# A change to a kernel

A Trainium2 kernel in Tile for eight cores. Each change is traced through the code before it is run; then its result is given, and at the end why.

## The inputs

From the reference program:

~~~python
D_MODEL = 1024
BATCH = 1
SEQ = 512
DEPTH = 2
DN_HEADS = 4
DN_HEAD_DIM = 128
DN_WIDTH = DN_HEADS * DN_HEAD_DIM
DN_CONV = 4
DN_CHUNK = 64
SWA_HEADS = 8
SWA_HEAD_DIM = 64
SWA_WIDTH = SWA_HEADS * SWA_HEAD_DIM
DILATED_CONFIGS = ((128, 1), (512, 4), (2048, 16))
ATTN_BLOCK = 128
ROPE_THETA = 500000.0
ROPE_DIM = SWA_HEAD_DIM // 4
D_MIX = DN_WIDTH + SWA_WIDTH
IN_SPLITS = (3 * DN_WIDTH, DN_WIDTH, DN_HEADS, DN_HEADS, SWA_WIDTH, SWA_WIDTH, SWA_WIDTH)
IN_WIDTH = sum(IN_SPLITS)
D_FF = 2816
FFN_CONV = 3
NORM_EPS = 1e-6
kernel_name = "hymba_style_deltanet_dilated_swa_convglu"
_drawn_inputs = setup_float32
def setup_float32(seed: int = 0) -> dict:
    key = jax.random.key(0)
    ks = jax.random.split(key, 16)
    f32 = jnp.float32
    def normal(k, shape, scale):
        return jax.random.normal(k, shape, f32) * scale
    def gain(k, shape):
        return 1.0 + 0.02 * jax.random.normal(k, shape, f32)
    x = normal(ks[0], (BATCH, SEQ, D_MODEL), 1.0)
    pre_mix_norm = gain(ks[1], (DEPTH, D_MODEL))
    w_in = normal(ks[2], (DEPTH, D_MODEL, IN_WIDTH), D_MODEL ** -0.5)
    dn_conv = normal(ks[3], (DEPTH, DN_CONV, 3 * DN_WIDTH), DN_CONV ** -0.5)
    dn_a_log = jnp.log(jax.random.uniform(ks[4], (DEPTH, DN_HEADS), f32, 1.0, 16.0))
    dt = jnp.exp(jax.random.uniform(ks[5], (DEPTH, DN_HEADS), f32, math.log(1e-3), math.log(1e-1)))
    dn_dt_bias = dt + jnp.log(-jnp.expm1(-dt))
    dn_out_norm = gain(ks[6], (DEPTH, DN_HEAD_DIM))
    w_out = normal(ks[7], (DEPTH, D_MIX, D_MODEL), D_MIX ** -0.5)
    post_mix_norm = gain(ks[8], (DEPTH, D_MODEL))
    pre_ffn_norm = gain(ks[9], (DEPTH, D_MODEL))
    ffn_up = normal(ks[10], (DEPTH, D_MODEL, 2 * D_FF), D_MODEL ** -0.5)
    ffn_conv = normal(ks[11], (DEPTH, FFN_CONV, 2 * D_FF), FFN_CONV ** -0.5)
    ffn_conv_bias = normal(ks[12], (DEPTH, 2 * D_FF), 0.02)
    ffn_down = normal(ks[13], (DEPTH, D_FF, D_MODEL), D_FF ** -0.5)
    post_ffn_norm = gain(ks[14], (DEPTH, D_MODEL))
    return {"x": x, "pre_mix_norm": pre_mix_norm, "w_in": w_in, "dn_conv": dn_conv,
            "dn_a_log": dn_a_log, "dn_dt_bias": dn_dt_bias, "dn_out_norm": dn_out_norm,
            "w_out": w_out, "post_mix_norm": post_mix_norm, "pre_ffn_norm": pre_ffn_norm,
            "ffn_up": ffn_up, "ffn_conv": ffn_conv, "ffn_conv_bias": ffn_conv_bias,
            "ffn_down": ffn_down, "post_ffn_norm": post_ffn_norm}
def setup_float32(seed=0):
    import zlib
    import numpy as np
    out = dict(_drawn_inputs(seed))
    spreads = {}
    factors = {'post_ffn_norm': 3.162}
    for name, (base, spread) in spreads.items():
        noise = np.random.default_rng([zlib.crc32(name.encode()), seed]).standard_normal(out[name].shape)
        drawn = base * np.exp(spread * noise) if base else spread * noise
        out[name] = __import__('jax').numpy.asarray(drawn.astype(out[name].dtype))
    for name, factor in factors.items():
        out[name] = (out[name] * factor).astype(out[name].dtype)
    return out
def setup_inputs():
    return {k: jnp.asarray(v).astype(jnp.bfloat16) for k, v in setup_float32(0).items()}
~~~

## The kernel

This version passes the check below. Parts that the changes do not touch are left out, as marked.

~~~python
import numpy as np
import ml_dtypes
import concourse.bass as bass
from concourse import mybir
BF = mybir.dt.bfloat16
F32 = mybir.dt.float32
ALU = mybir.AluOpType
ACT = mybir.ActivationFunctionType
# ... lines 9 to 15 stand in the diff
def input_shard_spec():
    return {"x": (None, MESH, None), "ffn_down": (None, MESH, None)}
def _consts():
    i = np.arange(128)
    ident = np.eye(128)
# ... lines 21 to 24 left out
    incl_t = (i[:, None] <= i[None, :]).astype(np.float32)
# ... lines 26 to 32 left out
    pos = np.arange(512, dtype=np.float64)
# ... lines 34 to 46 left out
    mult = ((d >= 0) & (d <= 128)).astype(int) + ((d >= 0) & (d % 4 == 0)) + ((d >= 0) & (d % 16 == 0))
    bias = np.where(mult > 0, 8.0 * np.log(np.maximum(mult, 1)), -240000.0)
# ... lines 49 to 52 left out
    return tobf(ident), tobf(c1), tobf(c2), f32(c3), f32(cf)
def kernel(tc, ins, outs):
    nc = tc.nc
    c0n, c1n, c2n, c3n, cfn = _consts()
    pools = [tc.sbuf_pool(name="cst", bufs=1), tc.sbuf_pool(name="wk", bufs=1), tc.sbuf_pool(name="sm", bufs=1),
             tc.psum_pool(name="ps", bufs=2)]
    cst, wkp, smp, psp = [p.__enter__() for p in pools]
# ... lines 60 to 66 stand in the diff
            tag = tag or alias.get(name, name)
            return wkp.tile(shape, dt, name=name, tag=tag, bufs=4 if tag in ("ge", "cv") else 2 if tag in two else 1)
    def sm(w, name, dt=F32):
        return smp.tile([128, w], dt, name=name, tag=name, bufs=1)
    def ps(tag, shape, dt=F32, name="ps"):
        return psp.tile(shape, dt, name=name, tag=tag)
    def bc(ap, shape):
        return ap.to_broadcast(shape)
    def dep(inst, on):
        tc.add_manual_dep(inst.ins, on.ins.name, mybir.DependencyInfo(mybir.DependencyClass.Sync, mybir.DependencyReason.DATA), reason="load pacing")
        return inst
    V, T, G = nc.vector, nc.tensor, nc.gpsimd
# ... lines 79 to 89 left out
    A.dma_start = staticmethod(nc.scalar.dma_start)
    def nosync(inst, names):
        for n in names:
            tc.add_manual_dep(inst.ins, n, mybir.DependencyInfo(mybir.DependencyClass.NoSync, mybir.DependencyReason.DATA), reason="table order")
# ... lines 94 to 100 left out
    if True:
        man = manual()
        A.preload_act_table_set(NLE)
# ... lines 104 to 109 stand in the diff
        norms = ("pre_mix_norm", "post_mix_norm", "pre_ffn_norm", "post_ffn_norm")
        def load_norm(n):
            A.dma_start(out=nrm_n[16 * n:16 * n + 16, :], in_=ins[norms[n]].rearrange("l (k p) -> (l k) p", p=128))
# ... lines 113 to 115 left out
        ident = c0[:]
        pid = nc.sync.partition_id()
        h = nc.sync.snap(pid // 2)
        h128 = nc.sync.snap(h * 128)
# ... lines 120 to 127 stand in the diff
            w = w_in[l]
            src = win[l].rearrange("(k p) c -> p k c", p=128)
            def seg(off, width, dcol, stride=None):
                if stride:
                    i = nc.sync.dma_start(out=w[:, :, dcol:dcol + 2 * width], in_=src[:, :, bass.ds(off, stride + 1)][:, :, 0:stride + 1:stride])
                else:
                    i = nc.sync.dma_start(out=w[:, :, dcol:dcol + width], in_=src[:, :, bass.ds(off, width)])
                if on is not None:
                    dep(i, on)
            if part != 1:
                seg(h128 + 512, 128, KK)
                seg(h + 2048, 1, KBA)
                seg(h + 2052, 1, KBA + 1)
                seg(p64 + 3080, 64, KBV)
            if part != 0:
                seg(p64 + 2056, 64, KBQ)
                seg(p64 + 2568, 64, KBK)
                if l == 0:
# ... lines 146 to 163 stand in the diff
        c1 = cst.tile(list(c1n.shape), BF, name="c1")
        c2 = cst.tile(list(c2n.shape), BF, name="c2")
        cf = cst.tile(list(cfn.shape), F32, name="cf")
        triu, mgt = cf[:, 0:128], cf[:, 128:256]
        perm = c1[:, 0:128]
        incl_t = c1[:, 128:256]
        strict = c1[:, 256:384]
        negmt = [c1[:, 384 + 128 * j:512 + 128 * j] for j in range(len(LEVELS))]
        cosT, sinT = c2[:, 0:512], c2[:, 512:1024]
        c3 = cst.tile(list(c3n.shape), F32, name="c3")
        w_out = [cst.tile([128, 8, 1024], BF, name=f"w_out{l}") for l in range(2)]
# ... lines 175 to 183 stand in the diff
                dep(nc.sync.dma_start(out=w_up[l][:, :, g, :], in_=src[:, :, bass.ds(pf352 + g * DFF, FL)]), on)
            dep(nc.sync.dma_start(out=w_dn[l][:, 0:2, :], in_=ins["ffn_down"][l, 0:256, :].rearrange("(k p) m -> p k m", p=128)), on)
            dep(nc.sync.dma_start(out=w_dn[l][0:96, 2, :], in_=ins["ffn_down"][l, 256:352, :]), on)
        def const(val, dt, name, w=128):
            t = cst.tile([128, w], dt, name=name)
            V.memset(t[:], val)
            return t
        ones_d = const(1.0 / 1024, BF, "ones_d")
# ... lines 192 to 204 stand in the diff
            t = cst.tile([128, rows], F32, name=name)
            V.tensor_copy(t[0:width, :], p[0:width, :])
            return t
        def norm_w(n, l):
            return nrm[:, 16 * n + 8 * l:16 * n + 8 * l + 8]
        def rms_rstd(src):
            sq = wk.tile([128, 8, 64], BF, "sq")
            A.activation(sq[:], src, ACT.Square)
            p = ps("g", [128, 64])
            for k in range(8):
                T.matmul(p[:], lhsT=ones_d[:], rhs=sq[:, k, :], start=(k == 0), stop=(k == 7))
            r = wk.tile([128, 64], F32, "rstd")
            A.activation(r[:], p[:], ACT.Ln, bias=eps6[:])
# ... lines 218 to 228 stand in the diff
                T.matmul(p[:], lhsT=ident, rhs=warm_src[:], start=True, stop=True)
        def send(xw, r, tag, nwarm):
            hT = []
            for q in range(4):
                ho = wk.tile([128, 2, 64], BF, f"ho{q}")
                lasth = V.tensor_tensor(ho[:], xw[:, 2 * q:2 * q + 2, :], bc(r[:].unsqueeze(1), [128, 2, 64]), ALU.mult)
                hT.append(gather(ho[:], tag, q))
# ... lines 236 to 238 left out
        class Rms:
# ... lines 240 to 244 left out
            def add(self, q):
# ... lines 246 to 252 left out
        class PostNorm:
            def __init__(self, yps, w):
                self.y, self.w, self.rms = yps, w, Rms()
                self.yw = wk.tile([128, 8, 64], F32, "yw")
# ... lines 257 to 259 left out
            def finish(self, xT, wpre, tag, nwarm):
                r = self.rms.rstd()
                warm(nwarm)
                yr = wk.tile([128, 8, 64], F32, "yw")
# ... lines 264 to 275 left out
                xw = wk.tile([128, 8, 64], F32, "xw")
                V.tensor_tensor(xw[:], xn[:], bc(wpre.unsqueeze(2), [128, 8, 64]), ALU.mult)
                r2 = rms2.rstd()
                hT, _ = send(xw, r2, tag, 9)
                return xn, hT
        px = ps("X", [128, 8, 64], BF)
# ... lines 282 to 285 left out
        xw = wk.tile([128, 8, 64], F32, "xw")
        V.tensor_tensor(xw[:], px[:], bc(norm_w(0, 0).unsqueeze(2), [128, 8, 64]), ALU.mult)
        V.tensor_copy(xT[:], px[:])
        hT, lasth = send(xw, rms_rstd(px[:]), "m0", 8)
        load_win(0, 1, lasth)
        fb_n = cst.tile([16, 384], BF, name="fb_n")
        V.memset(fb_n[:], 0.0)
        fcv = ins["ffn_conv"].rearrange("l j c -> (l j) c")
        fbi = ins["ffn_conv_bias"]
        nc.sync.dma_start(out=fb_n[0:6, 0:FL], in_=fcv[:, bass.ds(pf352, FL)])
        nc.sync.dma_start(out=fb_n[6:12, 0:FL], in_=fcv[:, bass.ds(pf352 + DFF, FL)])
        nc.sync.dma_start(out=fb_n[12:14, 0:FL], in_=fbi[:, bass.ds(pf352, FL)])
# ... lines 298 to 305 stand in the diff
        V.tensor_scalar(negea[:], negea[:], -1.0, None, ALU.mult)
        V.tensor_copy(dtb[:], ab[:, 1, :])
        dcd = {}
        def build_dcd(l):
            for s in (1, 0, 2):
                d = cst.tile([128, 4, 128], BF, name=f"dcd{l}{s}")
# ... lines 312 to 317 left out
        def build_fcd(l):
            for g in range(2):
                d = cst.tile([128, 3, 128], BF, name=f"fcd{l}{g}")
                for j in range(3):
                    c = g * 6 + l * 3 + j
                    V.tensor_scalar(d[0:96, j, 0:96], ident[0:96, 0:96], fbp[2][0:96, c:c + 1], None, ALU.mult)
                fcd[l, g] = d
# ... lines 325 to 334 stand in the diff
                for k in ks:
# ... lines 336 to 354 stand in the diff
            pre1 = A.preload_act_table_set(EXPT)
            done(man)
            iss = tc.issue_after(pre1.ins)
# ... lines 358 to 556 stand in the diff
            T.matmul(prot[:], lhsT=perm, rhs=bqk[:], start=True, stop=True)
            rc = wk.tile([128, 512], BF, "rc")
            nosync(V.tensor_tensor(rc[:], bqk[:], cosT, ALU.mult), [hold])
            rs = wk.tile([128, 512], BF, "rs")
            V.tensor_tensor(rs[:], prot[:], sinT, ALU.mult)
            qr = wk.tile([64, 512], BF, "qr")
# ... lines 563 to 569 stand in the diff
                n = 128 * (t + 1)
                pss = ps("g", [128, 512], name="pss")
                T.matmul(pss[:, 0:n], lhsT=qr[:, 128 * t:128 * t + 128], rhs=kr[:, 0:n], start=True, stop=True)
                Sb = wk.tile([128, 512], F32, "Sb")
                mx = sm(1, f"mx{t}")
                V.tensor_tensor_reduce(Sb[:, 0:n], pss[:, 0:n], c3[:, offs[t]:offs[t] + n], 1.0, -1e30, ALU.add, ALU.max, mx[:])
# ... lines 576 to 582 left out
            def at_b(t):
                n = 128 * (t + 1)
                pPT = ps("g", [128, 512], BF, name="pPT")
                for kb in range(t + 1):
                    T.transpose(pPT[:, 128 * kb:128 * kb + 128], Pn[t][:, 128 * kb:128 * kb + 128], ident)
                PT = wk.tile([128, 512], BF, "PT")
# ... lines 589 to 629 stand in the diff
            pn.rms.add(3)
            xT, hF = pn.finish(xT, norm_w(2, l), f"f{l}", 5)
            A.preload_act_table_set(GELU)
            if l == 0:
                fbp.extend(param_t(fb_n[:, 128 * i:128 * i + 128], 16, 128, f"fbp{i}") for i in range(3))
# ... lines 635 to 638 left out
            def upm(i, gg, ks):
                if ks[0] == 0:
# ... lines 641 to 647 stand in the diff
            def tap(i, gg, j):
                return fbp[i][0:fw[i], gg * 6 + l * 3 + j:gg * 6 + l * 3 + j + 1]
            def uconv_a(i, gg):
                w = fw[i]
                cv = wk.tile([128, 512], F32, "cv")
                A.activation(cv[0:w, :], pu[i, gg][0:w, :], ACT.Identity, bias=fbp[i][0:w, 12 + 2 * gg + l:13 + 2 * gg + l], scale=tap(i, gg, 2))
                cvo[i, gg] = cv
            def uconv_v(i, gg):
                w, p, cv = fw[i], pu[i, gg], cvo[i, gg]
# ... lines 657 to 664 left out
            def uconv_pe(i, gg):
                up = xps["kq"[gg]]
                A.copy(up[0:fw[i], 3:515], pu[i, gg][0:fw[i], :])
                return up
            def uconv_mm(i, gg, up):
                w = fw[i]
                pc = ps("V", [128, 512], name="pcv")
# ... lines 672 to 720 left out
            at = wk.tile([128, 512], BF, "act2")
# ... lines 722 to 726 left out
            py2 = [ps("X", [128, 2, 64], name="py2") for i in range(4)]
            pn = PostNorm(py2, norm_w(3, l))
            drs = []
            def rsum(mp):
# ... lines 731 to 737 stand in the diff
                    cp("AV"[mi], ds[:, :, mi, :], pds[m][:].rearrange("p (s t) -> p s t", s=8))
                dr = cst.tile([128, 8, 128], BF, name=f"drcv{mp}_{l}", tag=f"drcv{mp}")
                with tc.collective(replica_groups=G8, shared_outs=[dr[:]], sems=1, stream=f"rs{l}{mp}") as cc:
                    inc = cc.remote_dma_broadcast_einops(dr[:], ds[:].rearrange("p s m t -> p s (m t)"), remote_sem=cc.sems[0],
                                                         rearrange="R p S f -> S p R f")
                    cc.wait_inc(cc.sems[0], inc, acquire=[dr[:]])
# ... lines 744 to 756 left out
            xT, hT = pn.finish(xT, norm_w(0, 1), "m1" if l == 0 else None, 5)
# ... lines 758 to 765 left out
        with tc.collective(replica_groups=G8, shared_outs=[fin[:]], sems=1, stream="fin") as cc:
            inc = cc.remote_dma_broadcast_einops(fin[:], fo[:], remote_sem=cc.sems[0], repeat="R p f -> S p R f")
            cc.wait_inc(cc.sems[0], inc, acquire=[fin[:]])
# ... lines 769 to 772 left out
~~~

## The check

Each version is built for the chip and then run in the instruction-level simulator with its race detector on. The run must end, and the outputs must be finite and agree with the reference within bounds. A version can fail by a data race, a semaphore race, a deadlock, NaN or inf, wrong values, a read of memory that it has not written, or a refusal by the build. The simulator fills memory that was never written with NaN and refuses most reads of bytes that still belong to an earlier tile. Tile gives a tile its slot at its first write; tiles of one tag take their slots in the order in which the code first writes them, while other ready work may be reordered; a deadlock over slots is found when the kernel is built.

## Change 1, to the kernel above

~~~diff
--- before.py
+++ after.py
@@ -9,7 +9,8 @@
 G8 = [list(range(8))]
 EPS = 1e-6
 MESH = ("core_a", "core_b", "hbm")
-KQ, KK, KV, KZ, KBQ, KBK, KBV, KBA, WC = 0, 128, 256, 384, 448, 512, 576, 640, 642
+KQ, KK, KV, KZ, KBQ, KBK, KBV, KBA, WC = 0, 128, 256, 384, 512, 576, 640, 704, 706
+TW = 259
 DFF = 2816
 FL = 352
 LEVELS = [1, 2, 4, 8, 16, 32, 64]
@@ -60,7 +61,7 @@
     E = mybir.EngineType
     two = {"xT", "S", "P", "PT", "up", "Sb", "yw", "cv"}
     two |= {f"{n}{g}" for n in "XU" for g in range(2)}
-    alias = {"ktok": "k2", "qt0": "lm0", "xw": "yw", "th": "cv", "ro": "yw", "og": "yw", "act0": "gtD", "act1": "vb", "act2": "nek", "xp_q": "up", "xp_k": "up", "xp_v": "up"}
+    alias = {"ktok": "k2", "qt0": "lm0", "xw": "yw", "th": "cv", "ro": "yw", "og": "yw", }
     class wk:
         @staticmethod
         def tile(shape, dt, name, tag=None):
@@ -104,6 +105,7 @@
         x_own = cst.tile([64, 1024], BF, name="x_own")
         nc.sync.dma_start(out=x_own[:], in_=ins["x"][0])
         c0d, c1d, c2d, c3d, cfd = (nc.inline_tensor(a, name=n) for a, n in ((c0n, "c0"), (c1n, "c1"), (c2n, "c2"), (c3n, "c3"), (cfn, "cf")))
+        csd = nc.inline_tensor(np.concatenate([np.zeros((1, 128)), np.ones((1, 128))]).astype(np.float32), name="cs")
         c0 = cst.tile(list(c0n.shape), BF, name="c0")
         A.dma_start(out=c0[:], in_=c0d[:, :])
         nrm_n = cst.tile([64, 128], BF, name="nrm_n")
@@ -120,8 +122,14 @@
         p64 = nc.sync.snap(pid * 64)
         pf352 = nc.sync.snap(pid * FL)
         half = nc.sync.snap(pid % 2)
-        oth = nc.sync.snap(h128 + (half * -64 + 64))
-        hf = nc.sync.snap(half * 64)
+        pe_pid = nc.tensor.partition_id()
+        pe_win = nc.tensor.snap(pe_pid % 2 * 256 + 1)
+        pe_own = nc.tensor.snap(pe_pid // 4)
+        pe_st = nc.tensor.snap(pe_pid // 2 * 2)
+        v_pid = nc.vector.partition_id()
+        v_half2 = nc.vector.snap(v_pid % 2 * 2)
+        v_half4 = nc.vector.snap(v_pid % 2 * 4)
+        a_half64 = nc.scalar.snap(nc.scalar.partition_id() % 2 * 64)
         win = ins["w_in"]
         w_in = [cst.tile([128, 8, WC], BF, name=f"w_in{l}") for l in range(2)]
         def load_win(l, part, on=None):
@@ -146,18 +154,18 @@
                     dep(nc.sync.dma_start(out=cf[:], in_=cfd[:, :]), on)
                     dep(nc.sync.dma_start(out=c1[:], in_=c1d[:, :]), on)
                 seg(h128, 128, KQ)
-                seg(p64 + 1024, 64, KV)
-                seg(oth + 1024, 64, KV + 64)
-                seg(p64 + 1536, 64, KZ)
+                seg(h128 + 1024, 128, KV)
+                seg(h128 + 1536, 128, KZ)
         load_win(0, 0)
         cv_n = cst.tile([8, 3, 128], BF, name="cv_n")
         dcv = ins["dn_conv"].rearrange("l j c -> (l j) c")
         nc.sync.dma_start(out=cv_n[:, 0, :], in_=dcv[:, bass.ds(h128, 128)])
         nc.sync.dma_start(out=cv_n[:, 1, :], in_=dcv[:, bass.ds(h128 + 512, 128)])
-        nc.sync.dma_start(out=cv_n[:, 2, 0:64], in_=dcv[:, bass.ds(p64 + 1024, 64)])
-        nc.sync.dma_start(out=cv_n[:, 2, 64:128], in_=dcv[:, bass.ds(oth + 1024, 64)])
-        on_n = cst.tile([2, 64], BF, name="on_n")
-        nc.sync.dma_start(out=on_n[:], in_=ins["dn_out_norm"][:, bass.ds(hf, 64)])
+        nc.sync.dma_start(out=cv_n[:, 2, :], in_=dcv[:, bass.ds(h128 + 1024, 128)])
+        on_n = cst.tile([2, 128], BF, name="on_n")
+        nc.sync.dma_start(out=on_n[:], in_=ins["dn_out_norm"][:, :])
+        hmask = cst.tile([128, 1], F32, name="hmask")
+        nc.sync.dma_start(out=hmask[:], in_=csd[bass.ds(half, 1), :].rearrange("o p -> p o"))
         ab = cst.tile([128, 2, 2], BF, name="ab")
         for j, nm in enumerate(("dn_a_log", "dn_dt_bias")):
             nc.sync.dma_start(out=ab[:, j, :], in_=ins[nm][:, bass.ds(h, 1)].rearrange("l o -> o l").partition_broadcast(128))
@@ -175,9 +183,7 @@
         w_up = [cst.tile([128, 8, 2, FL], BF, name=f"w_up{l}") for l in range(2)]
         w_dn = [cst.tile([128, 3, 1024], BF, name=f"w_dn{l}") for l in range(2)]
         def load_out(l, on):
-            for hh in range(2):
-                dep(nc.sync.dma_start(out=w_out[l][64 * hh:64 * hh + 64, :, :],
-                                      in_=ins["w_out"][l, 512 * hh:512 * hh + 512, :].rearrange("(r p) m -> p r m", p=64)), on)
+            dep(nc.sync.dma_start(out=w_out[l][:], in_=ins["w_out"][l].rearrange("(r p) m -> p r m", p=128)), on)
         def load_ffn(l, on):
             src = ins["ffn_up"][l].rearrange("(k p) c -> p k c", p=128)
             for g in range(2):
@@ -192,13 +198,19 @@
         ones_1 = const(1.0, BF, "ones_1")
         ones_h = const(1.0 / 128, BF, "ones_h")
         ones_f = const(1.0, F32, "ones_f")
-        xps = {n: cst.tile([128, 515], BF, name="xp" + n) for n in "kqv"}
-        for n in "kqv":
+        xps = {n: cst.tile([128, 515], BF, name="xp" + n) for n in "kq"}
+        for n in "kq":
             V.memset(xps[n][:, 0:3], 0.0)
+        hTs = [cst.tile([128, 2, 516], BF, name=f"hT{q}") for q in range(4)]
+        for q in range(4):
+            V.memset(hTs[q][:, :, 0:4], 0.0)
+        msgd = const(0.0, BF, "msgd", 512)
+        vtok = cst.tile([128, 4, 128], BF, name="vtok")
+        V.memset(vtok[:], 0.0)
         warm_src = const(0.0, BF, "warm_src", 512)
         eps6 = const(EPS, F32, "eps6", 1)
         epsq = const(128 * EPS * EPS, F32, "epsq", 1)
-        halfp = const(0.5, F32, "halfp", 4)
+        halfp = const(0.5, F32, "halfp", 2)
         def param_t(src, rows, width, name):
             p = ps("g", [128, rows], BF, name="pt")
             T.transpose(p[0:width, :], src, ident[0:rows, 0:rows])
@@ -218,11 +230,11 @@
             A.activation(r[:], r[:], ACT.Exp, scale=-0.5)
             return r
         def gather(ho, tag, q):
-            ev = cst.tile([128, 2, 8, 64], BF, name=f"hT{tag}{q}", tag=f"hT{q}")
-            with tc.collective(replica_groups=G8, shared_outs=[ev[:]], sems=1, stream=f"ag{tag}{q}") as cc:
-                inc = cc.remote_dma_broadcast_einops(ev[:], ho, remote_sem=cc.sems[0], repeat="R p k t -> S p k R t")
-                cc.wait_inc(cc.sems[0], inc, acquire=[ev[:]])
-            return ev
+            ev = hTs[q][:, :, 4:516].rearrange("p k (r t) -> p k r t", r=8)
+            with tc.collective(replica_groups=G8, shared_outs=[ev], sems=1, stream=f"ag{tag}{q}") as cc:
+                inc = cc.remote_dma_broadcast_einops(ev, ho, remote_sem=cc.sems[0], repeat="R p k t -> S p k R t")
+                cc.wait_inc(cc.sems[0], inc, acquire=[ev])
+            return hTs[q]
         def warm(n):
             p = ps("g", [128, 512], name="warm")
             for i in range(n):
@@ -298,8 +310,8 @@
         nc.sync.dma_start(out=fb_n[14:16, 0:FL], in_=fbi[:, bass.ds(pf352 + DFF, FL)])
         dep(nc.sync.dma_start(out=c2[:], in_=c2d[:, :]), lasth)
         cvp = [param_t(cv_n[:, s, :], 8, 128, f"cvp{s}") for s in range(3)]
-        onp = param_t(on_n[:], 2, 64, "onp")
-        V.tensor_scalar(onp[0:64, :], onp[0:64, :], 0.5, None, ALU.mult)
+        onp = param_t(on_n[:], 2, 128, "onp")
+        V.tensor_scalar(onp[:], onp[:], 0.5, None, ALU.mult)
         negea = cst.tile([128, 2], F32, name="negea")
         dtb = cst.tile([128, 2], F32, name="dtb")
         A.activation(negea[:], ab[:, 0, :], ACT.Exp)
@@ -325,10 +337,15 @@
         for l in range(2):
             W = w_in[l]
             def h_(k, lo=0, n=512):
-                return hT[k // 2][:].rearrange("p k r t -> p k (r t)")[:, k % 2, lo:lo + n]
-            def proj(pp, c, wd, ks):
+                return hT[k // 2][:, k % 2, 4 + lo:4 + lo + n]
+            def hw_(k):
+                return hT[k // 2][:, k % 2, bass.ds(pe_win, TW)]
+            def projb(pp, ks):
                 for k in ks:
-                    i = T.matmul(pp[0:wd, :], lhsT=W[:, k, c:c + wd], rhs=h_(k), start=(k == 0), stop=(k == 7))
+                    T.matmul(pp[:], lhsT=W[:, k, KBQ:KBQ + 128], rhs=h_(k), start=(k == 0), stop=(k == 7))
+            def proj(pp, c, ks):
+                for k in ks:
+                    i = T.matmul(pp[:], lhsT=W[:, k, c:c + 128], rhs=hw_(k), start=(k == 0), stop=(k == 7))
                 return i
             pt = ps("V", [128, 4, 66], name="ptok")
             def projt(ks):
@@ -336,19 +353,21 @@
                     for t in range(4):
                         T.matmul(pt[:, t, :], lhsT=h_(k, 128 * t, 128), rhs=W[:, k, KBV:KBV + 66],
                                  start=(k == 0 and t == 0), stop=(k == 7), skip_group_check=True)
-            pk = ps("X", [128, 512], name="pk")
+            pk = ps("X", [128, TW], name="pk")
             for q_ in range(4):
                 projt(range(2 * q_, 2 * q_ + 2))
-                first = proj(pk, KK, 128, range(2 * q_, 2 * q_ + 2))
+                first = proj(pk, KK, range(2 * q_, 2 * q_ + 2))
             if l == 0:
                 dep(nc.sync.dma_start(out=c3[:], in_=c3d[:, :]), first)
                 load_out(0, first)
                 load_ffn(0, first)
                 load_win(1, 2, first)
                 load_out(1, first)
-            ad = sm(4, "ad")
-            V.tensor_scalar(ad[:], pt[:, :, 65], dtb[:, l:l + 1], None, ALU.add)
-            aa = sm(4, "aa")
+            ba = smp.tile([128, 2, 2], F32, name="ba", tag="ba", bufs=1)
+            V.tensor_copy(ba[:], pt[:, bass.ds(v_half2, 2), 64:66])
+            ad = sm(2, "ad")
+            V.tensor_scalar(ad[:], ba[:, :, 1], dtb[:, l:l + 1], None, ALU.add)
+            aa = sm(2, "aa")
             V.scalar_tensor_tensor(aa[:], ad[:], -1.0, ad[:], ALU.mult, ALU.min)
             A.activation(aa[:], aa[:], ACT.Exp)
             A.activation(aa[:], aa[:], ACT.Ln, bias=1.0)
@@ -358,199 +377,133 @@
             iss.__enter__()
             A.log.clear()
             def cp(eng, out, src):
-                (A.copy if eng == "A" else V.tensor_copy)(out, src)
+                return (A.copy if eng == "A" else V.tensor_copy)(out, src)
             def conv(xp, s, tag):
-                pc = ps(tag, [128, 512], name="pc")
+                pc = ps(tag, [128, 256], name="pc")
                 for j in range(4):
-                    T.matmul(pc[:], lhsT=dcd[l, s][:, j, :], rhs=xp[:, j:j + 512], start=(j == 0), stop=(j == 3))
+                    T.matmul(pc[:], lhsT=dcd[l, s][:, j, :], rhs=xp[:, j:j + 256], start=(j == 0), stop=(j == 3))
                 return pc
             def silu(pc, n):
-                th = wk.tile([128, 512], F32, "th")
+                th = wk.tile([128, 256], F32, "th")
                 A.activation(th[:], pc[:], ACT.Tanh)
-                a = wk.tile([128, 512], BF, "silu_" + n)
+                a = wk.tile([128, 256], BF, "silu_" + n)
                 V.scalar_tensor_tensor(a[:], th[:], 1.0, pc[:], ALU.add, ALU.mult)
                 return a
-            V.tensor_copy(xps["k"][:, 3:515], pk[:])
-            g = sm(4, "g")
+            xk = wk.tile([128, TW], BF, "xk")
+            V.tensor_copy(xk[:], pk[:])
+            g = sm(2, "g")
             V.scalar_tensor_tensor(g[:], ad[:], 0.0, aa[:], ALU.max, ALU.add)
             V.tensor_scalar(g[:], g[:], negea[:, l:l + 1], None, ALU.mult)
-            am = wk.tile([128, 4, 128], F32, "am")
-            for c in range(4):
+            am = wk.tile([128, 2, 128], F32, "am")
+            for c in range(2):
                 V.tensor_scalar(am[:, c, :], strict, g[:, c:c + 1], None, ALU.mult)
-            beta = sm(4, "beta")
-            A.activation(beta[:], pt[:, :, 64], ACT.Tanh, scale=0.5)
-            pck = conv(xps["k"], 1, "f")
+            beta = sm(2, "beta")
+            A.activation(beta[:], ba[:, :, 0], ACT.Tanh, scale=0.5)
+            pck = conv(xk, 1, "f")
             ka = silu(pck, "k")
-            k2 = wk.tile([128, 512], BF, "k2")
+            k2 = wk.tile([128, 256], BF, "k2")
             V.tensor_tensor(k2[:], ka[:], ka[:], ALU.mult)
             V.tensor_scalar(beta[:], beta[:], 0.5, 0.5, ALU.mult, ALU.add)
-            vtok = wk.tile([128, 4, 64], BF, "vtok")
-            pgt = ps("g", [128, 4, 128], name="pgt")
-            for c in range(4):
+            pgt = ps("g", [128, 2, 128], name="pgt")
+            for c in range(2):
                 T.matmul(pgt[:, c, :], lhsT=am[:, c, :], rhs=triu, start=True, stop=True)
-            pg = ps("V", [128, 16], name="pg")
+            pg = ps("V", [128, 6], name="pg")
             for n, m in enumerate((triu, mgt, ones_f[:])):
-                T.matmul(pg[:, 4 * n:4 * n + 4], lhsT=m, rhs=g[:], start=True, stop=True)
-            pb = ps("X", [128, 512], name="pb")
-            proj(pb, KBQ, 128, range(8))
-            gt = wk.tile([128, 4, 128], BF, "gt")
+                T.matmul(pg[:, 2 * n:2 * n + 2], lhsT=m, rhs=g[:], start=True, stop=True)
+            gt = wk.tile([128, 2, 128], BF, "gt")
             gti = A.activation(gt[:], pgt[:], ACT.Exp)
-            nosync(A.copy(vtok[:], pt[:, :, 0:64]), [gti.ins.name])
-            eg = sm(12, "eg")
-            A.activation(eg[:], pg[:, 0:12], ACT.Exp)
-            eG, eD, dc = eg[:, 0:4], eg[:, 4:8], eg[:, 8:12]
-            pkk = ps("g", [128, 4, 128], name="pkk")
-            for c in range(4):
+            nosync(A.copy(vtok[:, :, bass.ds(a_half64, 64)], pt[:, :, 0:64]), [gti.ins.name])
+            eg = sm(6, "eg")
+            A.activation(eg[:], pg[:], ACT.Exp)
+            eG, eD, dc = eg[:, 0:2], eg[:, 2:4], eg[:, 4:6]
+            pkk = ps("g", [128, 2, 128], name="pkk")
+            for c in range(2):
                 T.matmul(pkk[:, c, :], lhsT=ka[:, 128 * c:128 * c + 128], rhs=ka[:, 128 * c:128 * c + 128], start=True, stop=True)
-            pssq = ps("V", [128, 4], name="pssq")
-            for c in range(4):
+            pssq = ps("V", [128, 2], name="pssq")
+            for c in range(2):
                 T.matmul(pssq[:, c:c + 1], lhsT=k2[:, 128 * c:128 * c + 128], rhs=ones_1[:, 0:1], start=True, stop=True)
-            sse = sm(4, "sse")
+            sse = sm(2, "sse")
             V.tensor_scalar(sse[:], pssq[:], EPS, None, ALU.add)
-            Dm = sm(4, "Dm")
+            Dm = sm(2, "Dm")
             V.reciprocal(Dm[:], sse[:])
             V.tensor_tensor(Dm[:], Dm[:], beta[:], ALU.mult)
-            LT = wk.tile([128, 4, 128], BF, "LT")
-            for c in range(4):
+            LT = wk.tile([128, 2, 128], BF, "LT")
+            for c in range(2):
                 V.scalar_tensor_tensor(LT[:, c, :], pkk[:, c, :], Dm[:, c:c + 1], gt[:, c, :], ALU.mult, ALU.mult)
             lm = []
             for j in range(len(LEVELS)):
-                m = wk.tile([128, 4, 128], BF, f"lm{j}")
-                lmi = (V if j < 2 else G).tensor_tensor(m[:], LT[:], bc(negmt[j].unsqueeze(1), [128, 4, 128]), ALU.mult)
+                m = wk.tile([128, 2, 128], BF, f"lm{j}")
+                lmi = (V if j < 2 else G).tensor_tensor(m[:], LT[:], bc(negmt[j].unsqueeze(1), [128, 2, 128]), ALU.mult)
                 lm.append(m)
                 if j == 1:
                     hold = lmi.ins.name
-            rinv = sm(4, "rinv")
+            rinv = sm(2, "rinv")
             G.tensor_tensor(rinv[:], sse[:], halfp[:], ALU.pow)
-            gtm = wk.tile([128, 4, 128], BF, "gtm")
-            G.tensor_tensor(gtm[:], gt[:], bc(incl_t.unsqueeze(1), [128, 4, 128]), ALU.mult)
-            DeD = sm(4, "DeD")
+            gtm = wk.tile([128, 2, 128], BF, "gtm")
+            G.tensor_tensor(gtm[:], gt[:], bc(incl_t.unsqueeze(1), [128, 2, 128]), ALU.mult)
+            DeD = sm(2, "DeD")
             V.tensor_tensor(DeD[:], Dm[:], eD, ALU.mult)
-            negG = sm(4, "negG")
+            negG = sm(2, "negG")
             V.tensor_scalar(negG[:], eG, -1.0, None, ALU.mult)
-            pXU = [ps("X", [128, 2, 2, 128], name=f"pXU{g_}") for g_ in range(2)]
+            pXU = [ps("X", [128, 2, 128], name=f"pXU{c}") for c in range(2)]
             X, U = [None, None], [None, None]
             mmx = dict(stop=True, skip_group_check=True)
-            def evac(g_, last):
-                X[g_] = wk.tile([128, 2, 128], BF, f"X{g_}")
-                cp("AV"[g_], X[g_][:], pXU[g_][:, 0])
+            def evac(c, last):
+                X[c] = wk.tile([128, 128], BF, f"X{c}")
+                cp("AV"[c], X[c][:], pXU[c][:, 0])
                 if not last:
-                    U[g_] = wk.tile([128, 2, 128], BF, f"U{g_}")
-                    cp("VA"[g_], U[g_][:], pXU[g_][:, 1])
-            for g_ in range(2):
-                for cc_ in range(2):
-                    c = 2 * g_ + cc_
-                    T.matmul(pXU[g_][:, 0, cc_, :], lhsT=ident, rhs=ident, start=(cc_ == 0), **mmx)
-                    T.matmul(pXU[g_][:, 1, cc_, :], lhsT=ident, rhs=ident, start=False, **mmx)
-                    T.matmul(pXU[g_][:, 0, cc_, :], lhsT=lm[0][:, c, :], rhs=ident, start=False, **mmx)
-                    T.matmul(pXU[g_][:, 1, cc_, :], lhsT=ident, rhs=lm[0][:, c, :], start=False, **mmx)
-                evac(g_, False)
+                    U[c] = wk.tile([128, 128], BF, f"U{c}")
+                    cp("AV"[c], U[c][:], pXU[c][:, 1])
+            for c in range(2):
+                T.matmul(pXU[c][:, 0, :], lhsT=ident, rhs=ident, start=True, **mmx)
+                T.matmul(pXU[c][:, 1, :], lhsT=ident, rhs=ident, start=False, **mmx)
+                T.matmul(pXU[c][:, 0, :], lhsT=lm[0][:, c, :], rhs=ident, start=False, **mmx)
+                T.matmul(pXU[c][:, 1, :], lhsT=ident, rhs=lm[0][:, c, :], start=False, **mmx)
+                evac(c, False)
             for j in range(1, len(LEVELS)):
                 last = j == len(LEVELS) - 1
                 ws = []
-                for g_ in range(2):
-                    pv = ps("V", [128, 2, 128], name="pv")
-                    for cc_ in range(2):
-                        T.matmul(pv[:, cc_, :], lhsT=lm[j][:, 2 * g_ + cc_, :], rhs=X[g_][:, cc_, :], start=(cc_ == 0), **mmx)
-                    w = wk.tile([128, 2, 128], BF, f"W{g_}")
-                    cp("AV"[g_], w[:], pv[:])
+                for c in range(2):
+                    pv = ps("V", [128, 128], name="pv")
+                    T.matmul(pv[:], lhsT=lm[j][:, c, :], rhs=X[c][:], start=True, stop=True)
+                    w = wk.tile([128, 128], BF, f"W{c}")
+                    cp("AV"[c], w[:], pv[:])
                     ws.append(w)
-                for g_ in range(2):
-                    w = ws[g_]
-                    for cc_ in range(2):
-                        T.matmul(pXU[g_][:, 0, cc_, :], lhsT=U[g_][:, cc_, :], rhs=w[:, cc_, :], start=False, **mmx)
+                for c in range(2):
+                    T.matmul(pXU[c][:, 0, :], lhsT=U[c][:], rhs=ws[c][:], start=False, **mmx)
                     if not last:
-                        for cc_ in range(2):
-                            T.matmul(pXU[g_][:, 1, cc_, :], lhsT=w[:, cc_, :], rhs=U[g_][:, cc_, :], start=False, **mmx)
-                    evac(g_, last)
+                        T.matmul(pXU[c][:, 1, :], lhsT=ws[c][:], rhs=U[c][:], start=False, **mmx)
+                    evac(c, last)
+            pb = ps("f", [128, 512], name="pb")
+            projb(pb, range(8))
             act_out = {"k": ka}
             def branch(n, c, s):
-                p = ps("f", [128, 512], name="p" + n)
-                proj(p, c, 128, range(8))
-                i = (V.tensor_copy if n == "q" else A.copy)(xps[n][:, 3:515], p[:])
+                p = ps("f", [128, TW], name="p" + n)
+                proj(p, c, range(8))
+                xp = wk.tile([128, TW], BF, "x" + n)
+                i = cp("V" if n == "q" else "A", xp[:], p[:])
                 if n == "q":
                     nosync(i, [hold])
-                act_out[n] = silu(conv(xps[n], s, "f"), n)
+                act_out[n] = silu(conv(xp, s, "f"), n)
             branch("q", KQ, 0)
             def tr(a, tag):
-                p = ps(tag, [128, 4, 128], BF, name="ptr")
-                for c in range(4):
+                p = ps(tag, [128, 2, 128], BF, name="ptr")
+                for c in range(2):
                     T.transpose(p[:, c, :], a[:, 128 * c:128 * c + 128], ident)
                 return p
-            R = wk.tile([128, 4, 256], BF, "R")
+            R = wk.tile([128, 2, 256], BF, "R")
             qa = act_out["q"]
             ptk = tr(ka, "f")
-            ktok = wk.tile([128, 4, 128], BF, "ktok")
+            ktok = wk.tile([128, 2, 128], BF, "ktok")
             A.copy(ktok[:], ptk[:])
-            nek = wk.tile([128, 4, 128], BF, "nek")
-            G.tensor_tensor(R[:, :, 0:128], ktok[:], bc(DeD[:].unsqueeze(2), [128, 4, 128]), ALU.mult)
-            G.tensor_tensor(nek[:], ktok[:], bc(negG[:].unsqueeze(2), [128, 4, 128]), ALU.mult)
-            pqk = ps("f", [128, 4, 128], name="pqk")
-            for c in range(4):
+            nek = wk.tile([128, 2, 128], BF, "nek")
+            G.tensor_tensor(R[:, :, 0:128], ktok[:], bc(DeD[:].unsqueeze(2), [128, 2, 128]), ALU.mult)
+            G.tensor_tensor(nek[:], ktok[:], bc(negG[:].unsqueeze(2), [128, 2, 128]), ALU.mult)
+            pqk = ps("f", [128, 2, 128], name="pqk")
+            for c in range(2):
                 T.matmul(pqk[:, c, :], lhsT=ka[:, 128 * c:128 * c + 128], rhs=qa[:, 128 * c:128 * c + 128], start=True, stop=True)
-            for c in range(4):
+            for c in range(2):
                 V.scalar_tensor_tensor(R[:, c, 128:256], pqk[:, c, :], Dm[:, c:c + 1], gtm[:, c, :], ALU.mult, ALU.mult)
-            zs = wk.tile([64, 512], BF, "zs")
-            pz_ = ps("f", [128, 512], name="pz_")
-            proj(pz_, KZ, 64, range(8))
-            thz = wk.tile([128, 512], F32, "th")
-            A.activation(thz[0:64, :], pz_[0:64, :], ACT.Tanh, scale=0.5)
-            V.scalar_tensor_tensor(zs[:], thz[0:64, :], 1.0, pz_[0:64, :], ALU.add, ALU.mult)
-            branch("v", KV, 2)
-            va = act_out["v"]
-            ptv = tr(va, "f")
-            vb = wk.tile([128, 4, 128], BF, "vb")
-            V.tensor_tensor(vb[:], ptv[:], bc(rinv[:].unsqueeze(2), [128, 4, 128]), ALU.mult)
-            ptq = tr(qa, "f")
-            qtok = wk.tile([128, 4, 128], BF, "qtok")
-            qt0 = wk.tile([128, 4, 128], BF, "qt0")
-            A.copy(qt0[:], ptq[:])
-            G.tensor_tensor(qtok[:], qt0[:], bc(eG.unsqueeze(2), [128, 4, 128]), ALU.mult)
-            q2 = wk.tile([128, 512], BF, "q2")
-            A.activation(q2[:], qa[:], ACT.Square, scale=float(np.sqrt(128 * EPS)))
-            ZY = wk.tile([128, 4, 256], BF, "ZY")
-            AQ = wk.tile([128, 4, 256], BF, "AQ")
-            pzs = []
-            for c2_ in range(2):
-                pz = ps("V", [128, 2, 256], name="pz")
-                for cc_ in range(2):
-                    c = 2 * c2_ + cc_
-                    T.matmul(pz[:, cc_, :], lhsT=X[c2_][:, cc_, :], rhs=R[:, c, :], start=True, stop=True)
-                cp("AV"[c2_], ZY[:, 2 * c2_:2 * c2_ + 2, :], pz[:])
-            for c2_ in range(2):
-                pa = ps("X", [128, 2, 256], name="pa")
-                for cc_ in range(2):
-                    c = 2 * c2_ + cc_
-                    T.matmul(pa[:, cc_, 128:256], lhsT=qtok[:, c, :], rhs=ident, start=(cc_ == 0), stop=False, skip_group_check=True)
-                for cc_ in range(2):
-                    c = 2 * c2_ + cc_
-                    T.matmul(pa[:, cc_, :], lhsT=nek[:, c, :], rhs=ZY[:, c, :], start=False, stop=True, skip_group_check=True)
-                cp("AV"[c2_], AQ[:, 2 * c2_:2 * c2_ + 2, :], pa[:])
-            po = [ps("V", [128, 256], name=f"po{i}") for i in range(2)]
-            S = None
-            for c in range(4):
-                if c < 3:
-                    pS = ps("f", [128, 128], name="pS")
-                    T.matmul(pS[:], lhsT=ZY[:, c, 0:128], rhs=vb[:, c, :], start=True, stop=(c == 0))
-                    if c:
-                        T.matmul(pS[:], lhsT=AQ[:, c, 0:128], rhs=S[:], start=False, stop=True)
-                    Sn = wk.tile([128, 128], BF, "S")
-                    if c:
-                        V.scalar_tensor_tensor(Sn[:], S[:], dc[:, c:c + 1], pS[:], ALU.mult, ALU.add)
-                    else:
-                        V.tensor_copy(Sn[:], pS[:])
-                oc = po[c // 2][:, 128 * (c % 2):128 * (c % 2) + 128]
-                T.matmul(oc, lhsT=vb[:, c, :], rhs=ZY[:, c, 128:256], start=(c % 2 == 0), stop=(c == 0), skip_group_check=True)
-                if c:
-                    T.matmul(oc, lhsT=S[:], rhs=AQ[:, c, 128:256], start=False, stop=True, skip_group_check=True)
-                if c < 3:
-                    S = Sn
-            o2 = wk.tile([128, 512], BF, "o2")
-            og = wk.tile([64, 512], F32, "og")
-            hs = [slice(0, 256), slice(256, 512)]
-            for i, e in enumerate(hs):
-                A.activation(o2[:, e], po[i][:], ACT.Square)
-                V.scalar_tensor_tensor(og[:, e], po[i][0:64, :], onp[0:64, l:l + 1], zs[:, e], ALU.mult, ALU.mult)
             bqk = wk.tile([128, 512], BF, "bqk")
             nosync(A.copy(bqk[:], pb[:]), [gti.ins.name])
             prot = ps("g", [128, 512], name="prot")
@@ -563,7 +516,7 @@
             kr = wk.tile([64, 512], BF, "kr")
             V.tensor_tensor(qr[:], rc[0:64, :], rs[0:64, :], ALU.add)
             V.tensor_tensor(kr[:], rc[64:128, :], rs[64:128, :], ALU.add)
-            msg = wk.tile([128, 512], BF, "msg")
+            msga = wk.tile([128, 512], BF, "msga")
             offs = [0, 128, 384, 768]
             Pn = [None] * 4
             def at_a(t):
@@ -589,41 +542,114 @@
                 A.copy(PT[:, 0:n], pPT[:, 0:n])
                 pob = ps("g", [128, 128], name="pob")
                 for kb in range(t + 1):
-                    T.matmul(pob[64:128, :], lhsT=vtok[:, kb, :], rhs=PT[:, 128 * kb:128 * kb + 128],
+                    T.matmul(pob[:], lhsT=vtok[:, kb, :], rhs=PT[:, 128 * kb:128 * kb + 128],
                              start=(kb == 0), stop=(kb == t))
-                A.copy(msg[64:128, 128 * t:128 * t + 128], pob[64:128, :])
+                A.copy(msga[:, 128 * t:128 * t + 128], pob[:])
             at_a(0)
             at_a(1)
             at_b(0)
+            branch("v", KV, 2)
+            va = act_out["v"]
+            ptv = tr(va, "f")
+            vb = wk.tile([128, 2, 128], BF, "vb")
+            V.tensor_tensor(vb[:], ptv[:], bc(rinv[:].unsqueeze(2), [128, 2, 128]), ALU.mult)
+            ptq = tr(qa, "f")
+            qtok = wk.tile([128, 2, 128], BF, "qtok")
+            qt0 = wk.tile([128, 2, 128], BF, "qt0")
+            A.copy(qt0[:], ptq[:])
+            G.tensor_tensor(qtok[:], qt0[:], bc(eG.unsqueeze(2), [128, 2, 128]), ALU.mult)
+            q2 = wk.tile([128, 256], BF, "q2")
+            A.activation(q2[:], qa[:], ACT.Square, scale=float(np.sqrt(128 * EPS)))
             at_a(2)
             at_b(1)
+            zs = wk.tile([128, 256], BF, "zs")
+            pz_ = ps("f", [128, TW], name="pz_")
+            proj(pz_, KZ, range(8))
+            thz = wk.tile([128, 256], F32, "th")
+            A.activation(thz[:], pz_[:, 3:TW], ACT.Tanh, scale=0.5)
+            V.scalar_tensor_tensor(zs[:], thz[:], 1.0, pz_[:, 3:TW], ALU.add, ALU.mult)
             at_a(3)
             at_b(2)
             at_b(3)
+            def exch(src, name):
+                mx_all = cst.tile([128, 8, 64], BF, name=f"{name}{l}", tag=name)
+                with tc.collective(replica_groups=G8, shared_outs=[mx_all[:]], sems=1, stream=f"{name}{l}") as cc:
+                    inc = cc.remote_dma_broadcast_einops(mx_all[:], src.rearrange("p (s t) -> p s t", s=8), remote_sem=cc.sems[0],
+                                                         rearrange="R p S t -> S p R t")
+                    cc.wait_inc(cc.sems[0], inc, acquire=[mx_all[:]])
+                return mx_all
+            mx_a = exch(msga[:], "mxa")
+            ZY = wk.tile([128, 2, 256], BF, "ZY")
+            for c in range(2):
+                pz = ps("V", [128, 256], name="pz")
+                T.matmul(pz[:], lhsT=X[c][:], rhs=R[:, c, :], start=True, stop=True)
+                cp("AV"[c], ZY[:, c, :], pz[:])
+            pB = ps("V", [128, 128], name="pB")
+            T.matmul(pB[:], lhsT=ZY[:, 0, 0:128], rhs=vb[:, 0, :], start=True, stop=True)
+            S1 = wk.tile([128, 128], BF, "S1")
+            A.copy(S1[:], pB[:])
+            paA = ps("X", [128, 256], name="paA")
+            T.matmul(paA[:, 128:256], lhsT=qtok[:, 1, :], rhs=ident, start=True, stop=False, skip_group_check=True)
+            T.matmul(paA[:], lhsT=nek[:, 1, :], rhs=ZY[:, 1, :], start=False, stop=True, skip_group_check=True)
+            AQ1 = wk.tile([128, 256], BF, "AQ1")
+            V.tensor_copy(AQ1[:], paA[:])
+            pS = ps("V", [128, 128], name="pS")
+            T.matmul(pS[:], lhsT=ZY[:, 1, 0:128], rhs=vb[:, 1, :], start=True, stop=False)
+            T.matmul(pS[:], lhsT=AQ1[:, 0:128], rhs=S1[:], start=False, stop=True)
+            S2 = wk.tile([128, 128], BF, "S2")
+            V.scalar_tensor_tensor(S2[:], S1[:], dc[:, 1:2], pS[:], ALU.mult, ALU.add)
+            stf = cst.tile([128, 8, 128], BF, name=f"stf{l}", tag="stf")
+            with tc.collective(replica_groups=G8, shared_outs=[stf[:]], sems=1, stream=f"stf{l}") as cc:
+                inc = cc.remote_dma_broadcast_einops(stf[:], S2[:], remote_sem=cc.sems[0], repeat="R p f -> S p R f")
+                cc.wait_inc(cc.sems[0], inc, acquire=[stf[:]])
+            paB = ps("X", [128, 256], name="paB")
+            T.matmul(paB[:, 0:128], lhsT=qtok[:, 0, :], rhs=ident, start=True, stop=False, skip_group_check=True)
+            T.matmul(paB[:, 0:128], lhsT=nek[:, 0, :], rhs=ZY[:, 0, 128:256], start=False, stop=True, skip_group_check=True)
+            T.matmul(paB[:, 128:256], lhsT=ZY[:, 0, 0:128], rhs=nek[:, 0, :], start=False, stop=True, skip_group_check=True)
+            M0 = wk.tile([128, 128], BF, "M0")
+            V.scalar_tensor_tensor(M0[:], ident, dc[:, 0:1], paB[:, 128:256], ALU.mult, ALU.add)
+            Gm = wk.tile([128, 256], BF, "Gm")
+            V.tensor_scalar(Gm[:, 0:128], paB[:, 0:128], hmask[:], None, ALU.mult)
+            pG = ps("f", [128, 128], name="pG")
+            T.matmul(pG[:], lhsT=M0[:], rhs=AQ1[:, 128:256], start=True, stop=True)
+            V.tensor_scalar(Gm[:, 128:256], pG[:], hmask[:], None, ALU.mult)
+            po = ps("V", [128, 256], name="po")
+            for c in range(2):
+                T.matmul(po[:, 128 * c:128 * c + 128], lhsT=vb[:, c, :], rhs=ZY[:, c, 128:256], start=(c == 0), stop=False, skip_group_check=True)
+            T.matmul(po[:, 128:256], lhsT=S1[:], rhs=AQ1[:, 128:256], start=False, stop=False, skip_group_check=True)
             iss.__exit__(None, None, None)
             names = list(A.log)
             man = manual()
             nosync(A.preload_act_table_set(NLE), names)
-            pos_ = [ps("f", [128, 256], name="pos") for i in range(2)]
-            ro = wk.tile([64, 512], F32, "ro")
-            for i, e in enumerate(hs):
-                T.matmul(pos_[i][:], lhsT=ones_1[:], rhs=q2[:, e], start=True, stop=False)
-                T.matmul(pos_[i][:], lhsT=ones_h[:], rhs=o2[:, e], start=False, stop=True)
-                A.activation(ro[:, e], pos_[i][0:64, :], ACT.Ln, bias=epsq[0:64, :])
-                A.activation(ro[:, e], ro[:, e], ACT.Exp, scale=-0.5)
-                V.tensor_tensor(msg[0:64, e], og[:, e], ro[:, e], ALU.mult)
-            mx_all = cst.tile([128, 8, 64], BF, name=f"mixr{l}", tag="mixr")
-            with tc.collective(replica_groups=G8, shared_outs=[mx_all[:]], sems=1, stream=f"mx{l}") as cc:
-                inc = cc.remote_dma_broadcast_einops(mx_all[:], msg[:].rearrange("p (s t) -> p s t", s=8), remote_sem=cc.sems[0],
-                                                     rearrange="R p S t -> S p R t")
-                cc.wait_inc(cc.sems[0], inc, acquire=[mx_all[:]])
-            warm(6)
+            mxp = wk.tile([128, 4, 64], BF, "mxp")
+            mxv = mx_a[:].rearrange("p (j s) t -> p j s t", s=2)
+            V.tensor_tensor(mxp[:], mxv[:, :, 0, :], mxv[:, :, 1, :], ALU.add)
+            T.matmul(po[:], lhsT=stf[:, bass.ds(pe_st, 1), :], rhs=Gm[:], start=False, stop=True, skip_group_check=True)
+            o2 = wk.tile([128, 256], BF, "o2")
+            og = wk.tile([128, 256], F32, "og")
+            ro = wk.tile([128, 256], F32, "ro")
+            A.activation(o2[:], po[:], ACT.Square)
+            V.scalar_tensor_tensor(og[:], po[:], onp[:, l:l + 1], zs[:], ALU.mult, ALU.mult)
+            pos = ps("f", [128, 256], name="pos")
+            T.matmul(pos[:], lhsT=ones_1[:], rhs=q2[:], start=True, stop=False)
+            T.matmul(pos[:], lhsT=ones_h[:], rhs=o2[:], start=False, stop=True)
+            A.activation(ro[:], pos[:], ACT.Ln, bias=epsq[:])
+            A.activation(ro[:], ro[:], ACT.Exp, scale=-0.5)
+            V.tensor_tensor(msgd[:].rearrange("p (s f) -> p s f", f=64)[:, bass.ds(v_half4, 4), :], og[:].rearrange("p (s f) -> p s f", f=64),
+                            ro[:].rearrange("p (s f) -> p s f", f=64), ALU.mult)
+            mx_d = exch(msgd[:], "mxd")
             py = [ps("XXVV"[i], [128, 2, 64], name="py") for i in range(4)]
+            for m in range(8):
+                for j in range(4):
+                    T.matmul(py[m // 2][:, m % 2, :], lhsT=w_out[l][:, 4 + j, 128 * m:128 * m + 128], rhs=mxp[:, j, :],
+                             start=(m % 2 == 0 and j == 0), stop=False, skip_group_check=True)
+            warm(3)
             pn = PostNorm(py, norm_w(1, l))
             for q in range(4):
                 for m in (2 * q, 2 * q + 1):
-                    for r in range(8):
-                        T.matmul(py[q][:, m % 2, :], lhsT=w_out[l][:, r, 128 * m:128 * m + 128], rhs=mx_all[:, r, :], start=(r == 0), stop=(r == 7))
+                    for r in range(4):
+                        T.matmul(py[q][:, m % 2, :], lhsT=w_out[l][:, r, 128 * m:128 * m + 128],
+                                 rhs=mx_d[:].rearrange("p (h s) t -> p h s t", s=2)[:, r, bass.ds(pe_own, 1), :], start=False, stop=(r == 3), skip_group_check=True)
                 pn.piece(q)
                 if q:
                     pn.rms.add(q - 1)
@@ -641,7 +667,7 @@
                     pu[i, gg] = ps("Xf"[gg], [128, 512], name="pu")
                 for k in ks:
                     r_ = T.matmul(pu[i, gg][0:fw[i], :], lhsT=w_up[l][:, k, gg, 128 * i:128 * i + fw[i]],
-                                  rhs=hF[k // 2][:].rearrange("p k r t -> p k (r t)")[:, k % 2, :],
+                                  rhs=hF[k // 2][:, k % 2, 4:516],
                                   start=(k == 0), stop=(k == 7))
                 return r_
             cvo, acts = {}, {}
@@ -731,7 +757,7 @@
                 for r in range(8):
                     T.matmul(py2[mp][:].rearrange("p m t -> p (m t)"), lhsT=ident, rhs=drs[mp][:, r, :], start=(r == 0), stop=(r == 7))
             for mp in range(4):
-                ds = wk.tile([128, 8, 2, 64], BF, f"dsnd{mp}", tag=("R", "ZY", "AQ", "Sb")[mp])
+                ds = wk.tile([128, 8, 2, 64], BF, f"dsnd{mp}", tag=("dsnd0", "dsnd1", "dsnd2", "Sb")[mp])
                 for mi in range(2):
                     m = 2 * mp + mi
                     dmm(m, [2] if m < 6 else [0, 1, 2])
~~~

### Trace

1. Hunks in order.
- Column map: KZ widens to 128, so KBQ, KBK, KBV, KBA and WC become 512, 576, 640, 704 and 706. `TW = 259` is new.
- Aliases for act0..2 and the xp names go.
- `csd` is a [2,128] table of zeros and ones.
- New registers on PE, DVE and ACT.
- V and Z are loaded per head; `cv_n`, `on_n` and `hmask` change with them.
- `w_out` loads as 8 blocks of 128 rows.
- Persistent `hTs` [128,2,516], `msgd` and `vtok` appear; `xps` keeps k and q.
- `gather` writes columns 4:516.
- Projections split into windowed `proj` and full `projb`; `pb` moves from tag X to f.
- DeltaNet runs two chunks per core, with a state broadcast `stf`.
- The mix exchange splits into `mxa` and `mxd`, and the output projection into two parts.
- `dsnd` tags change.

2. Does the column map hold? KQ, KK, KV and KZ take 0..511 in four 128s. KBQ and KBK take 64 each to 639, KBV 640..703, KBA 704..705. `W[:, k, KBV:KBV + 66]` ends at 706 = WC. Sources `h128 + 1024` and `h128 + 1536` end at most at 1536 and 2048, matching IN_SPLITS. Closed.

3. Does the window read unwritten or out-of-range columns? Token t stands at column 4+t. For half 0, `pe_win` is 1, so columns 1..259 give tokens -3..255; columns 1..3 come from `V.memset(hTs[q][:, :, 0:4], 0.0)`. For half 1 it is 257, and 257+259 = 516, the row's end. The conv reads `xp[:, j:j + 256]`, at j=3 ending at 259. A bf16 start at an odd element is a multiple of 2 bytes, which is the element-size alignment the SBUF page of the Trainium skill asks for.

4. Can a remote write overtake a reader of `hTs`? The m0, f0, m1 and f1 gathers share four persistent tiles. Each has `shared_outs=[ev]` and `acquire=[ev]`, and every reader of the previous contents (`h_`, `hw_`, `hF`) is earlier in code, so the new write is a tracked write-after-read on the same tile. Slot reuse carried the same conflict before; now it is an overlap of accesses. The memset columns 0:4 are disjoint from 4:516.

5. Scalars. `ba` copies chunks `v_half2` and +1 from `pt`, columns 64:66: beta at 0, a at 1. `sm(2, ...)`, `halfp` of width 2, `pg` of width 6 and `eg` slices 0:2, 2:4, 4:6 agree. Every register is snapped on the engine that uses it: DVE for `ba` and `msgd`, ACT for `vtok`, PE for matmul operands, SP for `hmask`.

6. Tag f, with two banks: does `pb` starve it? Order: pck, pb, pq, conv q, ptk, pqk. pb holds one bank until `A.copy(bqk[:], pb[:])`. pq is freed by the xp copy, then the conv takes that bank; silu frees it for ptk, ktok's copy frees that for pqk, and the R loop frees that. Each release precedes the next write in code and needs nothing from later. The bqk copy needs only pb and gti. The next f tiles (v, its conv, ptv, ptq, pz_, pG, pos) each have a reader ahead of the second successor. No cycle.

7. Tags V and X. V: pt, pg, pssq, twelve pv, pz twice, pB, pS, po, then py[2], py[3]. pt is freed by the `ba` and `vtok` copies. py[2] takes the bank pS leaves after S2; py[3] needs po freed by o2 and og, both traced before the py matmuls, and those need only `stf` and `Gm`. X: pk, pXU0, pXU1, paA, paB, py[0], py[1]; pXU banks end at the last evac, paA at AQ1, paB at M0 and Gm. Closed by code order.

8. Accumulation flags. paA: start on 128:256 clears the bank's bits, so the full-width second matmul overwrites 0:128 and adds on 128:256, as the PSUM page says of clear and set bits. paB's third matmul meets clear bits on 128:256. po starts at c=0 only; c=1 overwrites, later ones add. py starts at `m % 2 == 0 and j == 0`: m=0 j=0 clears, m=1 j=0 overwrites 64:128, and the DeltaNet matmuls at r=0..3 add. No second start intervenes in a bank.

9. Is the state algebra right? The part of one chunk's map that is linear in S is dc·S + AQkᵀS, with AQk = nekᵀ·ZYk. So M = dc0·I + ZY0kᵀ·nek0; `lhsT=ZY[:, 0, 0:128], rhs=nek[:, 0, :]` gives that term, and M0 adds `ident` times dc0. Chunk 1 adds SinᵀMᵀAQ1q; `lhsT=M0[:]` gives MᵀAQ1q. Chunk 0's share is qtok0 plus nek0ᵀ·ZY0q. Then `lhsT=stf[:, bass.ds(pe_st, 1), :]` selects core pid//2*2, the even core of the same head, whose S2 is its end state from zero. `hmask` reads csd row `half`: zeros for half 0, ones for half 1. The values agree.

10. Does the mix land on the right rows? Attention: vtok is zero but for columns 64·(pid%2), so msga carries one head in its half. Pairs (2j, 2j+1) sum in `mxp` to rows 512+128j, which is `w_out[l][:, 4 + j]`. DeltaNet: core S owns tokens 64S, made by half S//4 = `pe_own`; `mx_d` entry 2r+pe_own is head r, against w_out block r. For S=5, half 1, `v_half4` = 4: blocks 4..7 were written by odd cores. The unused blocks of msgd are zero, not NaN.

11. Persistent `vtok` and `msgd` in layer 1: rewrites hit the same columns, after layer 0's pob matmuls and the mxd0 send, tracked on the tile. Memsets precede all writes.

12. Operand legality. og takes po with SBUF zs; zs takes thz with pz_; M0 takes ident with paB; S2 takes S1 with pS: one PSUM tensor each. Gpsimd touches only SBUF. `pob[:]` uses K=128, M=128. The stationary `[128,1,128]` and moving `[128,1,64]` keep a size-1 dim against 2-D outputs; element counts match. The Trainium skill does not say how the builder treats that form.

13. Activation tables. o2's Square now follows the NLE preload. `rms_rstd` runs Square, Ln and Exp after the first NLE preload, so the function is likely in that set. Tanh uses all lie before `iss.__exit__`, within `names`.

14. Collectives. Streams mxa, stf and mxd are distinct per layer, each with `sems=1`, in the same order on all cores; no core's send waits on a later one. Within a core mxa depends on attention only, stf on S2, mxd on stf.

15. Space. w_in grows 2048 bytes, dsnd 6144, stf 2048; lm, X, U, AQ, R and silu tiles halve or better, roughly balancing. The total cannot be formed, and left-out lines might name `xps["v"]`, which is not visible.

16. Weighing: no step leaves a fault. The riskiest new access is the register-window read of `hTs`, closed by the 0:4 memset and 257+259 = 516. Next is the size-1 dim in matmul operands, a possible refusal that nothing printed confirms. The forecast is a pass.

Verdict before the run: it passes the check (chance of passing: 83 in 100).

### Result

The version passed the check.

## Why change 1 passed

A near version deadlocked:

~~~text
concourse.bass_interp.DeadlockException: Deadlock detected!
Tile warm_868 (needed by I-869, InstMatmult from kernel.py::241) is waiting for a slot of tag 'g' of pool 'ps' (bufs=2); all of that tag's slots are held by py_834, py_835.
If the tiles on a line above must be live at the same time, raise bufs= for their tag or give some of them another tag.
Core 0, ins I-870, InstMatmult from kernel.py::241 deadlocked waiting for instruction I-869, InstMatmult from kernel.py::241 to start in instruction I-870
Core 0, ins I-871, InstMatmult from kernel.py::241 deadlocked waiting for instruction I-870, InstMatmult from kernel.py::241 to start in instruction I-871
[cut]
~~~

From that version to this one:

~~~diff
--- before.py
+++ after.py
@@ -639,5 +639,5 @@
                             ro[:].rearrange("p (s f) -> p s f", f=64), ALU.mult)
             mx_d = exch(msgd[:], "mxd")
-            py = [ps("XXgg"[i], [128, 2, 64], name="py") for i in range(4)]
+            py = [ps("XXVV"[i], [128, 2, 64], name="py") for i in range(4)]
             for m in range(8):
                 for j in range(4):
~~~

The easy place to break is `py`. The change adds a loop that first writes all four `py` tiles with 32 matmuls (8 m by 4 j) ahead of `warm(3)`. From there each tile stays live until the later loop adds the `mx_d` product and `pn.piece(q)` uses it.

`warm` writes a tile of tag "g", and `ps` gives each tag two slots. The line that keeps it right is `py = [ps("XXVV"[i], ...)]`: X and V hold the accumulators, and no printed line between their first write and `pn.piece` writes another X or V tile.

The near version differs only in that string, `"XXgg"`. Its message says `warm_868`, needed by I-869, waits for tag 'g' held by `py_834, py_835`, which are `py[2]` and `py[3]`, the two that `"XXgg"` gives to that tag. They cannot be released before the `mx_d` matmuls, which are written after `warm(3)` on the same TensorE, and `man = manual()` makes TensorE issue in the written order here. So the cycle closes, and I-870 and I-871 wait behind I-869. The rule is the message's own: a tag's tiles live together may not outnumber its slots.

Before the change `warm(6)` stood ahead of the first `py` write. V is free in time because `o2` and `og`, the readers of `po`, precede the `py` matmuls.

On a chip. No chip run of this version is shown, and a pass in the simulator leaves that open.

The trace in hindsight. The forecast was right. Step 7 decided it for X and V: `py[3]` waits for `po`, read by `o2` and `og` earlier in the code. No step tested tag "g" against `warm(3)` while `py` is live, which is the risk the near version shows.

Step 7, "those need only `stf` and `Gm`": `og` also reads `onp` and `zs`, and `po` also needs `vb`, `ZY`, `S1` and `AQ1`, all written earlier. Step 6, "needs only pb and gti": the copy also falls inside `iss`, which orders it after `pre1`. Step 9, "Chunk 0's share is qtok0": with `lhsT=qtok[:, 0, :]` and `rhs=ident` the matmul gives the transpose of qtok0. Step 14, "mxa depends on attention only": `nosync` also orders `rc` after `hold`, and the `vtok` and `bqk` copies after `gti`, which are DeltaNet instructions written earlier. None of these changes a verdict.

The pass settles, for the check, step 12's size-1 operand dim and step 15's space and unseen `xps["v"]`. Step 13 rested on an inference about the table set.

To carry over. When a change writes PSUM accumulators before a helper that takes its own tile, and finishes them after it, check that their tag is not the helper's, or that slots remain for both.
